# A change to a kernel

A Trainium2 kernel in Tile. Each change is traced through the code before it is run; then its result is given, and at the end why.

## The inputs

From the reference program:

~~~python
D_MODEL = 1024
BATCH = 1
SEQ = 512
DEPTH = 1
CHUNK = 64
Q_BLOCK = 128
N_MEM = 256
HEAD_DIM = 64
A_HEADS = 4
A_QK_DIM = HEAD_DIM
A_V_DIM = 2 * HEAD_DIM
B_HEADS = 8
B_DIM = HEAD_DIM
B_LEFT_CHUNKS = 8
B_BAND = B_LEFT_CHUNKS + 1
REL_CLIP = 128
C_HEADS = 4
C_DIM = 128
D_FF = 2816
ROPE_THETA = 10000.0
EPS = 1e-6
NEG = -1e30
N_BRANCH = 3
A_Q = A_HEADS * 2 * A_QK_DIM
A_V = A_HEADS * A_V_DIM
B_W = B_HEADS * B_DIM
C_W = C_HEADS * C_DIM
BRANCH_W = 512
IN_COLS = 2 * A_Q + A_V + 3 * B_W + C_W
kernel_name = "hybrid_streaming_diff_chunk_mem_layer"
_first_inputs = setup_inputs
_narrow_inputs = setup_inputs
~~~

The reference program's inputs, by name, type and shape:

~~~text
x: float32 [1, 512, 1024]
mem: float32 [1, 256, 1024]
ffn1_norm: float32 [1, 1024]
ffn1_wg: float32 [1, 1024, 2816]
ffn1_wu: float32 [1, 1024, 2816]
ffn1_wd: float32 [1, 2816, 1024]
mix_norm: float32 [1, 1024]
w_in: float32 [1, 1024, 3584]
a_q_norm: float32 [1, 64]
a_k_norm: float32 [1, 64]
a_lambda: float32 [1, 4, 64]
a_sub_norm: float32 [1, 128]
b_q_norm: float32 [1, 64]
b_k_norm: float32 [1, 64]
b_rel_bias: float32 [1, 8, 257]
mem_norm: float32 [1, 1024]
w_mem_kv: float32 [1, 1024, 1024]
c_q_norm: float32 [1, 128]
c_k_norm: float32 [1, 128]
w_gate: float32 [1, 1024, 3072]
b_gate: float32 [1, 3072]
w_branch: float32 [1, 3, 512, 1024]
w_out: float32 [1, 1024, 1024]
ffn2_norm: float32 [1, 1024]
ffn2_wg: float32 [1, 1024, 2816]
ffn2_wu: float32 [1, 1024, 2816]
ffn2_wd: float32 [1, 2816, 1024]
final_norm: float32 [1, 1024]
~~~

## The kernel

This version passes the check below. Parts that the changes do not touch are left out, as marked.

~~~python
import math
from contextlib import ExitStack
import numpy as np
import concourse.bass as bass
import concourse.tile as tile
from concourse import mybir
from concourse.masks import make_identity
from concourse._compat import with_exitstack
F32 = mybir.dt.float32
F32R = mybir.dt.float32r
AF = mybir.ActivationFunctionType
ALU = mybir.AluOpType
AX = mybir.AxisListType
PSUM = bass.MemoryType.PSUM
P = 128
D = 1024
S = 512
NT = S // P
ND = D // P
DFF = 2816
NF = DFF // P
NM = 256
NMT = NM // P
EPS = 1e-6
NEG = -1e30
AHEAD = 600
PLAN_C0 = "p2 c.qt p2 c.sc p2 f4 c.sc2 p3 f2 c.qt f2 c.pt f4 c.pv"
PLAN_C = "c.sc f1 p2 u.ot c.ot p2 u.pt c.sc2 p2 u.qt p3 c.qt f1 u.sc f1 c.pt f1 u.pv f1 c.pv"
PLAN_A = "c.sc p2 c.ot c.sc2 p3 u.pt p2 u.qt u.ot p2 c.pt f2 u.sc f1 u.pv c.pv f3"
PLAN_B = "p5 u.pt p2 u.qt u.ot p2 f1 u.sc f1 u.pv f4"
PLAN_END = "p2 u.ot p1 u.pt p1 u.qt f1 u.sc f1 u.pv"
WARM = 32
LAMBDA_INIT = 0.8 - 0.6 * math.exp(-0.3 * 0)
C_SCALE = 128 ** -0.5
@with_exitstack
def layer_kernel(ctx: ExitStack, tc: tile.TileContext, a: dict, out: bass.AP):
    nc = tc.nc
    base = ctx.enter_context(tc.tile_pool(name="base", bufs=1))
    pp = ctx.enter_context(tc.tile_pool(name="pp", bufs=1, space=PSUM, reuse_waits="tile"))
    BANKS = {"s": 2, "g": 2, "p": 1, "o": 1, "t": 2}
    def f32(ap):
        return ap.bitcast(F32)
    def bank(tag):
        return pp.tile([P, 512], F32, tag=tag, name="ps_" + tag, bufs=BANKS[tag])
    turn = [0]
    def pair():
        tags = (("s", "s"), ("g", "g"), ("p", "o"))[turn[0] % 3]
        turn[0] += 1
        return [bank(t) for t in tags]
    def buf4k(name):
        return base.tile([P, 1024], F32, tag="raw", name=name, bufs=5)
    def split(raw, hi, lo, engine=None):
        nc.scalar.copy(out=hi, in_=raw)
        (engine or nc.vector).tensor_tensor(out=lo, in0=raw, in1=f32(hi), op=ALU.subtract)
    norm_pool = [None]
    def scratch(name):
        if isinstance(norm_pool[0], list):
            parts = norm_pool[0]
            parts.append(parts.pop(0))
            return parts[-1]
        pool, tag, bufs = norm_pool[0]
        return pool.tile([P, 1024], F32, tag=tag, name=name, bufs=bufs)
    def load(src, n):
        raw = buf4k("wraw")[:, :n]
        dst = raw
        if len(src.shape) == 3:
            dst = raw.rearrange("p (a b) -> p a b", a=src.shape[1])
        nc.sync.dma_start(out=dst, in_=src)
        return raw
    def weight(src, n, pool=None, tags=("whi", "wlo"), bufs=4, raw=None, engine=None):
        if raw is None:
            raw = load(src, n)
        hi, lo = ((pool or base).tile([P, 1024], F32R, tag=t, name=t, bufs=bufs)[:, :n] for t in tags)
        split(raw, hi, lo, engine)
        return hi, lo
    def mm3(ps, st, mv, first, last):
        nc.tensor.matmul(ps, lhsT=st[0], rhs=mv[0], start=first, stop=False)
        nc.tensor.matmul(ps, lhsT=st[0], rhs=mv[1], start=False, stop=False)
        return nc.tensor.matmul(ps, lhsT=st[1], rhs=mv[0], start=False, stop=last)
    def tiny(name, n=8, bufs=4):
        return base.tile([P, 8], F32, tag="y_" + name, name=name, bufs=bufs)[:, :n]
    def rsqrt(ms, who=""):
        n = ms.shape[-1]
        rs = tiny("rs" + who, n)
        nc.gpsimd.tensor_tensor(out=rs, in0=ms, in1=mhalf[:, :n], op=ALU.pow)
        return rs
    def rsqrt_mean(ss, n, inv, who):
        ms = tiny("ms" + who, n)
        nc.vector.tensor_scalar(out=ms, in0=ss, scalar1=inv, scalar2=EPS, op0=ALU.mult, op1=ALU.add)
        return rsqrt(ms, who)
    def load_gain(name):
        g = scratch("gain")
        nc.sync.dma_start(out=g, in_=a[name].partition_broadcast(P))
        return g[:, :512], g[:, 512:]
    def square_half(src, dump, ss):
        nc.scalar.activation(out=dump, in_=src, func=AF.Square, scale=1.0 / 32.0, accum_out=ss)
    def norm_half(xn, src, rs, gain, dh):
        d = slice(dh * 512, dh * 512 + 512)
        nc.vector.scalar_tensor_tensor(out=xn[:, d], in0=src[:, d], scalar=rs, in1=gain[dh],
                                       op0=ALU.mult, op1=ALU.mult)
    def transpose_half(xn, hh, hl, t, dh):
        ps = bank("t")
        for k in range(4):
            c = (dh * 4 + k) * P
            nc.tensor.transpose(ps[:, k * P:(k + 1) * P], xn[:, c:c + P], ident)
        cols = slice(t * P, (t + 1) * P)
        split(ps.rearrange("p (k t) -> p k t", k=4), hh[:, dh * 4:dh * 4 + 4, cols], hl[:, dh * 4:dh * 4 + 4, cols])
    def norm_T(src, ss, gain, h, t):
        ms = tiny("ms", 1)
        nc.vector.tensor_scalar(out=ms, in0=ss[:, 0:1], scalar1=EPS, scalar2=ss[:, 1:2], op0=ALU.add, op1=ALU.add)
        rs = rsqrt(ms)
        xn = scratch("xn")
        for dh in range(2):
            norm_half(xn, src, rs, gain, dh)
            transpose_half(xn, h[0], h[1], t, dh)
    def rows_T(src, gain, h, t):
        ss = tiny("ss", 2)
        dump = scratch("sq")
        for dh in range(2):
            d = slice(dh * 512, dh * 512 + 512)
            square_half(src[:, d], dump[:, d], ss[:, dh:dh + 1])
        norm_T(src, ss, gain, h, t)
    def new_hT():
        hh = base.tile([P, ND, S], F32R, tag="hh", name="hh")
        hl = base.tile([P, ND, S], F32R, tag="hl", name="hl")
        return hh, hl
    memp = tc.tile_pool(name="memp", bufs=1, reuse_waits="tile")
    mem_pool = memp.__enter__()
    norm_pool[0] = (mem_pool, "norm", 3)
    x_dram = nc.dram_tensor("x_mid", (S, D), F32, kind="Internal").ap()
    x_sb = base.tile([P, NT, D], F32, tag="xy", name="x_sb")
    x_v = a["x"].rearrange("(t p) d -> p t d", p=P)
    w1_raw = []
    for t in range(NT):
        nc.sync.dma_start(out=x_sb[:, t, :], in_=x_v[:, t, :])
        if t == 0:
# ... lines 137 to 139 left out
    ident = base.tile([P, P], F32, name="ident")
    make_identity(nc, ident)
    identr = base.tile([P, P], F32R, name="identr")
    nc.vector.tensor_copy(out=identr, in_=ident)
    mhalf = base.tile([P, 8], F32, name="mhalf")
    nc.vector.memset(mhalf, -0.5)
    warm = bank("s")
    for _ in range(WARM):
        nc.tensor.transpose(warm[:, 0:P], ident, ident)
    def add_product(x_sb, stat, nk, w, scale, after=None, rest_tags=None, after_half=None):
        chunks = [(k, min(2, nk - k)) for k in range(0, nk, 2)]
        ntail = 3
        sss = {}
        for dh in range(2):
            d = slice(dh * 512, dh * 512 + 512)
            acc = pair() + pair()
            def chunk(c, *where):
                k0, n = c
                src = w[k0 * P:(k0 + n) * P, d].rearrange("(k p) d -> p k d", p=P)
                return weight(src, n * 512, *where)
            def mms(t, c, wc):
                k0, n = c
                for k in range(n):
                    mm3(acc[t], stat(k0 + k, t), (wc[0][:, k * 512:k * 512 + 512], wc[1][:, k * 512:k * 512 + 512]),
                        k0 + k == 0, k0 + k == nk - 1)
            for c in chunks[:-ntail]:
                wc = chunk(c)
                for t in range(NT):
                    mms(t, c, wc)
            where = [(base, rest_tags, 2)] * 2 + [()] if rest_tags else [()] * ntail
            rest = [(c, chunk(c, *wh)) for c, wh in zip(chunks[-ntail:], where)]
            for t in range(NT):
                for c, wc in rest:
                    mms(t, c, wc)
                nc.vector.scalar_tensor_tensor(out=x_sb[:, t, d], in0=acc[t], scalar=scale, in1=x_sb[:, t, d],
                                               op0=ALU.mult, op1=ALU.add)
                if after:
                    if dh == 0:
                        sss[t] = tiny("sst", 2)
                    square_half(x_sb[:, t, d], acc[t], sss[t][:, dh:dh + 1])
                    if dh == 1:
                        after(t, sss[t])
                    elif after_half:
                        after_half(t)
    def ffn(pre, x_sb, h, after, between=None, raws=None, after_half=None):
        w1 = a[pre + "_w1"]
        wd = a[pre + "_wd"]
        hh, hl = h
        nf = NF // 2
        with tc.tile_pool(name=pre, bufs=1, reuse_waits="tile") as fp:
            for half in range(2):
                f0 = half * nf
                gt = []
                def up_mm(ps, w, c0, c1):
                    for k in range(ND):
                        o = slice(k * P, (k + 1) * P)
                        mm3(ps[:, c0:c1], (w[0][:, o], w[1][:, o]), (hh[:, k, c0:c1], hl[:, k, c0:c1]),
                            k == 0, k == ND - 1)
                def finish(ps_g, ps_u):
                    sg = fp.tile([P, S], F32, tag="sg", name="sg", bufs=2)
                    nc.scalar.activation(out=sg, in_=ps_g, func=AF.Silu)
                    pr = fp.tile([P, S], F32, tag="pr", name="pr", bufs=2)
                    nc.vector.tensor_tensor(out=pr, in0=sg, in1=ps_u, op=ALU.mult)
                    gh = fp.tile([P, S], F32R, tag="gh", name="gh", bufs=nf)
                    gl = fp.tile([P, S], F32R, tag="gl", name="gl", bufs=nf)
                    split(pr, gh, gl)
                    gt.append((gh, gl))
                ft = 0
                while ft < nf:
                    group = 2 if half == 0 and ft == 0 else 1
                    ws, pss = [], []
                    for i in range(group):
                        if raws and half == 0 and ft + i == 0:
                            ws.append([weight(None, 1024, raw=r, engine=nc.gpsimd) for r in raws])
                        else:
                            ws.append([weight(w1[f0 + ft + i, j], 1024) for j in range(2)])
                        pss.append(pair())
                    for c0, c1 in [(0, 256), (256, 512)] if group == 2 else [(0, 512)]:
                        for i in range(group):
                            for j in range(2):
                                up_mm(pss[i][j], ws[i][j], c0, c1)
                    for i in range(group):
                        finish(*pss[i])
                    ft += group
                def stat(k, t):
                    return tuple(g[:, t * P:(t + 1) * P] for g in gt[k])
                add_product(x_sb, stat, nf, wd[f0 * P:(f0 + nf) * P, :], 0.5, after if half else None,
                            after_half=after_half if half else None)
                if half == 0 and between:
                    between()
    mT = [mem_pool.tile([P, ND, NM], F32R, name=n) for n in ("mh", "ml")]
    def mem_rows():
        gain = load_gain("mem_norm")
        for t in range(NMT):
            mt = scratch("mt")
            nc.sync.dma_start(out=mt, in_=a["mem"][t * P:(t + 1) * P, :])
            rows_T(mt, gain, mT, t)
    h1 = new_hT()
    for t in range(NT):
        rows_T(x_sb[:, t, :], gain1, h1, t)
    mix_in = {}
    def row_mix(t, ss):
        if t == 0:
            mix_in["g"] = load_gain("mix_norm")
            mix_in["h"] = new_hT()
        norm_T(x_sb[:, t, :], ss, mix_in["g"], mix_in["h"], t)
        nc.sync.dma_start(out=x_dram[t * P:(t + 1) * P, :], in_=x_sb[:, t, :])
    ffn("ffn1", x_sb, h1, row_mix, between=mem_rows, raws=w1_raw)
    h2 = mix_in["h"]
    def heads(ap, n):
        return ap.rearrange("p (h d) -> p h d", h=n)
    def rows_product(acc, actT, w, c0, **where):
        for c in range(4):
            wc = weight(w[c * 256:(c + 1) * 256, c0:c0 + 512].rearrange("(k p) n -> p k n", p=P), 1024, **where)
            for t, ps in enumerate(acc):
                for j in range(2):
                    k, o = 2 * c + j, slice(j * 512, j * 512 + 512)
                    mm3(ps, tuple(m[:, k, t * P:(t + 1) * P] for m in actT), (wc[0][:, o], wc[1][:, o]),
                        k == 0, k == ND - 1)
        return acc
    def head_norm(src, dst, sq):
        nh, hd = src.shape[1], src.shape[2]
        nc.scalar.activation(out=sq, in_=src, func=AF.Square)
        ss = tiny("hss", nh)
        nc.vector.tensor_reduce(out=ss, in_=sq, axis=AX.X, op=ALU.add)
        rs = rsqrt_mean(ss, nh, 1.0 / hd, "h")
        nc.vector.tensor_tensor(out=dst, in0=src, in1=rs.unsqueeze(2).broadcast_to([P, nh, hd]), op=ALU.mult)
    def norm4(ps, yn, sq, gain):
        head_norm(heads(ps, 4), heads(yn, 4), heads(sq, 4))
        v = heads(yn, 4)
        nc.vector.tensor_tensor(out=v, in0=v, in1=gain.unsqueeze(1).broadcast_to([P, 4, 128]), op=ALU.mult)
        return yn
    def heads_T(yn, dst, cols):
        ps = bank("t")
        for h in range(4):
            nc.tensor.transpose(ps[:, h * P:(h + 1) * P], yn[:, h * P:(h + 1) * P], ident)
        split(heads(ps, 4), dst[0][:, :, cols], dst[1][:, :, cols])
    mem_w = dict(pool=mem_pool, tags=("mwh", "mwl"), bufs=2)
    gck, gcq = (mem_pool.tile([P, P], F32, name="gc" + n) for n in "kq")
    for g, n in ((gck, "k"), (gcq, "q")):
        nc.sync.dma_start(out=g, in_=a[f"c_{n}_norm"].partition_broadcast(P))
    mkT = [base.tile([P, 4, NM], F32R, tag="w4", name=n, bufs=2) for n in ("mkh", "mkl")]
    mk_ps = rows_product([bank("s") for _ in range(NMT)], mT, a["w_mem_kv"], 0, **mem_w)
    for t in range(NMT):
        yn = mem_pool.tile([P, 512], F32, tag="mk", name="mk", bufs=3)
        sq = mem_pool.tile([P, 512], F32, tag="mk", name="mksq", bufs=3)
        heads_T(norm4(mk_ps[t], yn, sq, gck), mkT, slice(t * P, (t + 1) * P))
    cq_ps = rows_product([bank(t) for t in ("p", "g", "g", "o")], h2, a["w_in"], 3072)
    y_sb = base.tile([P, ND, S], F32, tag="xy", name="y_sb")
    c_rows = y_sb[:, ND - NT:, :]
    for t in range(NT):
        sq = mem_pool.tile([P, 512], F32, tag="mk", name="cqsq", bufs=3)
        norm4(cq_ps[t], c_rows[:, t, :], sq, gcq)
    lam = mem_pool.tile([P, 512], F32, tag="mk", name="lam", bufs=3)
# ... lines 294 to 297 left out
    le = base.tile([P, 4], F32, name="le")
# ... lines 299 to 301 left out
    nc.vector.tensor_scalar(out=nlam, in0=le[:, 1:2], scalar1=-LAMBDA_INIT, scalar2=le[:, 0:1],
                            op0=ALU.add, op1=ALU.subtract)
    mv_ps = rows_product([bank("s") for _ in range(NMT)], mT, a["w_mem_kv"], 512, **mem_w)
    mv = base.tile([P, NMT, 512], F32, tag="kx", name="mv", bufs=2)
    for t in range(NMT):
        nc.scalar.copy(out=mv[:, t, :], in_=mv_ps[t])
    memp.__exit__(None, None, None)
    norm_pool[0] = (base, "raw", 5)
    mix = tc.tile_pool(name="mix", bufs=1, reuse_waits="tile")
    mp = mix.__enter__()
    def bcast(name, src, n):
        g = mp.tile([P, n], F32, name=name)
        nc.sync.dma_start(out=g, in_=src.partition_broadcast(P))
        return g
    gsub = bcast("gsub", a["a_sub_norm"], 128)
    nc.vector.tensor_scalar(out=gsub, in0=gsub, scalar1=1.0 - LAMBDA_INIT, scalar2=None, op0=ALU.mult)
    gb = mp.tile([P, 2, 64], F32, name="gb")
    ga = mp.tile([P, 2, 64], F32, name="ga")
    for g, pre in ((ga, "a"), (gb, "b")):
# ... lines 321 to 323 left out
    cg = mp.tile([P, NT, 2, 64], F32, name="cg")
    sg = mp.tile([P, NT, 2, 64], F32, name="sg")
# ... lines 326 to 335 left out
    hb = mp.tile([P, 24], F32, name="hb")
# ... lines 337 to 339 left out
    def p_tile(name):
        return mp.tile([P, 512], F32, tag="p", name=name, bufs=4)
    def pT_tile(name):
        return mp.tile([P, 512], F32, tag="pT", name=name, bufs=2)
    def proj_rows(ps, chunks, t, n):
        cols = slice(t * P, (t + 1) * P)
        for k in range(ND):
            w = chunks[k // 2]
            o = slice((k % 2) * n, (k % 2) * n + n)
            mm3(ps[:, :n], (h2[0][:, k, cols], h2[1][:, k, cols]), (w[0][:, o], w[1][:, o]), k == 0, k == ND - 1)
            yield
    def new_oT(name):
        return (mp.tile([P, 4, S], F32R, tag="oh", name=name + "h", bufs=2),
                mp.tile([P, 4, S], F32R, tag="ol", name=name + "l", bufs=2))
    def p_transposed(pt, n):
        ps = bank("t")
        for j in range(n):
            nc.tensor.transpose(ps[:, j * P:(j + 1) * P], pt[:, j * P:(j + 1) * P], ident)
        pT = pT_tile("pT")
        nc.scalar.copy(out=pT[:, :n * P], in_=ps[:, :n * P])
        return pT
    class MemStep:
        def __init__(self, i):
            self.i = i
            self.qs = slice(i * P, (i + 1) * P)
        def qt(self):
            self.cq = [mp.tile([P, 4, P], F32R, tag="gt", name=n, bufs=2) for n in ("cqh", "cql")]
            heads_T(c_rows[:, self.i, :], self.cq, slice(0, P))
        def sc(self):
            self.sum = tiny("csum", 4)
            self.pts = []
            self.scores(0)
        def sc2(self):
            self.scores(1)
# ... lines 374 to 388 left out
        def pt(self):
            self.pT = [p_transposed(pt, 4) for pt in self.pts]
        def pv(self):
            self.o = bank("s")
            for hp, pT in enumerate(self.pT):
                for j in range(4):
                    h, m = 2 * hp + j // NMT, j % NMT
                    hs = slice(h * P, (h + 1) * P)
                    nc.tensor.matmul(self.o[:, hs], lhsT=pT[:, j * P:(j + 1) * P], rhs=mv[:, m, hs],
                                     start=m == 0, stop=m == NMT - 1)
            nc.vector.reciprocal(out=self.sum, in_=self.sum)
            self.ot_sb = c_rows[:, self.i, :]
            nc.vector.tensor_tensor(out=heads(self.ot_sb, 4), in0=heads(self.o, 4),
                                    in1=self.sum.unsqueeze(2).broadcast_to([P, 4, P]), op=ALU.mult)
        def ot(self):
            ps = bank("t")
            for h in range(4):
                nc.tensor.transpose(ps[:, h * P:(h + 1) * P], self.ot_sb[:, h * P:(h + 1) * P], ident)
            split(heads(ps, 4), oc[0][:, :, self.qs], oc[1][:, :, self.qs])
    class Unit:
        def __init__(self, u):
            self.u, self.isa = u, u < 4
            self.ws = None
        def start(self):
            self.ws = [weight(a["w_u"][self.u, c], 768) for c in range(4)]
            self.qk = mp.tile([P, 4, S], F32R, tag="qk", name="qk", bufs=2)
            self.kx = base.tile([P, 2, S], F32R, tag="kx", name="kx", bufs=2)
            self.v = mp.tile([P, NT, P], F32, tag="vt", name="vt", bufs=2)
            if not self.isa:
                self.wb = base.tile([P, 2, 512], F32, tag="w4", name="wb", bufs=2)
                for c in range(2):
                    nc.sync.dma_start(out=self.wb[:, c, :], in_=a["relb"][(self.u - 4) * 2 + c])
                nc.gpsimd.memset(self.wb[0:64, :, 448:512], NEG)
    class UnitStep:
        def __init__(self, unit, i):
            self.un, self.i = unit, i
            self.qs = slice(i * P, (i + 1) * P)
        def proj(self):
# ... lines 427 to 431 left out
            with tc.high_priority(offset=AHEAD):
                x = heads(ps[:, 0:256], 4)
                sq = mp.tile([P, 4, 64], F32, tag="squ", name="squ", bufs=2)
# ... lines 435 to 439 left out
                y2 = mp.tile([P, 4, 64], F32, tag="y2", name="y2", bufs=2)
                xq, y2q = (v.rearrange("p (g c) d -> p g c d", g=2) for v in (x, y2))
                def rep(tab):
                    return tab.unsqueeze(2).broadcast_to([P, 2, 2, tab.shape[-1]])
                if un.isa:
                    yb = mp.tile([P, 4, 64], F32, tag="yb", name="yb", bufs=2)
# ... lines 446 to 455 left out
                hl = mp.tile([P, 4, 3, 64], F32R, tag="hl3", name="hl3", bufs=2)
# ... lines 457 to 505 left out
        def pt(self):
            self.pT = [p_transposed(pt, self.i + 1) for pt in self.pts]
        def pv(self):
# ... lines 509 to 515 left out
            self.ot_sb = ot = mp.tile([P, P], F32, tag="ot", name="ot", bufs=3)
# ... lines 517 to 526 left out
        def ot(self):
            un = self.un
            ps = self.o[:, P:2 * P]
            nc.tensor.transpose(ps, self.ot_sb, ident)
            split(ps, *(v[:, un.u % 4, self.qs] for v in oTs[un.u // 4]))
    def weight_blocks(src):
        for c in range(src.shape[0]):
            raw = load(src[c], 768)
            hi = mp.tile([P, 768], F32R, tag="fh", name="fh", bufs=2)
            lo = mp.tile([P, 768], F32R, tag="fl", name="fl", bufs=2)
            split(raw, hi, lo)
            for j in range(6):
                yield hi[:, j * P:(j + 1) * P], lo[:, j * P:(j + 1) * P]
    def gate(n, d, ws, dst):
        ps = bank("g")
        for k in range(ND):
            mm3(ps, next(ws), (h2[0][:, k, :], h2[1][:, k, :]), k == 0, k == ND - 1)
            if k == ND - 1:
                nc.scalar.activation(out=dst, in_=ps, func=AF.Tanh, scale=0.5, bias=hb[:, n * ND + d:n * ND + d + 1])
            yield
    def branch(d, ws, oT, g, first, done):
        ps = bank("g")
        for k in range(4):
            mm3(ps, next(ws), tuple(v[:, k, :] for v in oT), k == 0, k == 3)
            if k == 3:
                y = y_sb[:, d, :]
                nc.vector.scalar_tensor_tensor(out=g, in0=g, scalar=1.0, in1=ps, op0=ALU.add, op1=ALU.mult)
                if not first:
                    nc.gpsimd.tensor_tensor(out=y, in0=y, in1=g, op=ALU.add)
                if done:
                    done(d)
            yield
    def gates_first(n):
        ws = weight_blocks(a["w_gf"])
        for d in range(ND):
            yield from gate(n, d, ws, y_sb[:, d, :])
        for d in range(ND):
            yield from branch(d, ws, oc, y_sb[:, d, :], True, None)
    def gate_pieces(n, done=None):
        ws = weight_blocks(a["w_gb"][n])
        for d0 in range(0, ND, 2):
            gts = [mp.tile([P, S], F32, tag="gt", name="gt", bufs=2) for _ in range(2)]
            for j, gt in enumerate(gts):
                yield from gate(n, d0 + j, ws, gt)
            for j, gt in enumerate(gts):
                yield from branch(d0 + j, ws, oTs[n], gt, False, done)
    def advance(gen, n):
        for _ in range(n):
            next(gen, None)
# ... lines 576 to 580 left out
    def due(kind, stage):
        most = 1 if stage == "qt" and kind == "c" else NT
        steps = todo[kind, stage][:most]
        del todo[kind, stage][:most]
        for st in steps:
            with tc.high_priority(offset=AHEAD):
                getattr(st, stage)()
            if stage in nxt[kind]:
                todo[kind, nxt[kind][stage]].append(st)
    def born(kind, step):
        todo[kind, "qt"].append(step)
    def run(step, plan):
        work = {"p": step.proj() if step else fill, "f": fill}
        for item in plan.split():
            if "." in item:
                due(*item.split("."))
            else:
                advance(work[item[0]], int(item[1:]))
        if step:
            born("u", step)
    yT = []
    def y_done(d):
        if d == 0:
            yT.append(new_oT("y"))
        if d == 4:
            yT.append([mp.tile([P, 4, S], F32R, tag="qk", name=n, bufs=2) for n in ("yh", "yl")])
        yh, yl = (v[:, d % 4, :] for v in yT[d // 4])
        nc.scalar.mul(out=yh, in_=y_sb[:, d, :], mul=0.5)
        nc.vector.scalar_tensor_tensor(out=yl, in0=y_sb[:, d, :], scalar=0.5, in1=f32(yh),
                                       op0=ALU.mult, op1=ALU.subtract)
    def fillers():
        yield from gates_first(2)
        yield from gate_pieces(0)
        yield from gate_pieces(1, y_done)
    with tc.manual_schedule(engines={mybir.EngineType.PE}):
# ... lines 616 to 618 left out
        for u in range(8):
            un = Unit(u)
            for i in range(NT):
                if u in (0, 4) and i == 2:
                    oTs.append(new_oT("o" + "ab"[u // 4]))
                run(UnitStep(un, i), (PLAN_C0 if i == 0 else PLAN_C) if u == 0 else PLAN_A if u < 4 else PLAN_B)
        for _ in range(3):
            run(None, PLAN_END)
        for _ in fill:
            pass
    x_sb = base.tile([P, NT, D], F32, tag="xy", name="x_sb")
    for t in range(NT):
        nc.sync.dma_start(out=x_sb[:, t, :], in_=x_dram[t * P:(t + 1) * P, :])
    ffn_in = {}
    def row_ffn(t, ss):
        if t == 0:
            parts = [mp.tile([P, NT, 512], F32, tag=tag, name="norms", bufs=2) for tag in ("oh", "ol")]
            parts = [v.rearrange("p a b -> p (a b)")[:, o:o + 1024] for v in parts for o in (0, 1024)]
            norm_pool[0] = parts[:1]
            ffn_in["g"] = load_gain("ffn2_norm")
            norm_pool[0] = parts[1:]
            ffn_in["h"] = new_hT()
        norm_T(x_sb[:, t, :], ss, ffn_in["g"], ffn_in["h"], t)
    add_product(x_sb, lambda k, t: tuple(v[:, k % 4, t * P:(t + 1) * P] for v in yT[k // 4]), ND, a["w_out"], 1.0,
                row_ffn, rest_tags=("kx", "w4"))
    norm_pool[0] = (base, "raw", 5)
    mix.__exit__(None, None, None)
    gf = []
    def row_half(t):
        if t == 0:
            gf.extend(load_gain("final_norm"))
        v = x_sb[:, t, :512]
        nc.gpsimd.tensor_tensor(out=v, in0=v, in1=gf[0], op=ALU.mult)
    def row_out(t, ss):
        ms = tiny("ms", 1)
        nc.vector.tensor_scalar(out=ms, in0=ss[:, 0:1], scalar1=EPS, scalar2=ss[:, 1:2], op0=ALU.add, op1=ALU.add)
        rs = rsqrt(ms)
        xn = scratch("xn")
        nc.scalar.mul(out=xn[:, :512], in_=x_sb[:, t, :512], mul=rs)
        nc.sync.dma_start(out=out[t * P:(t + 1) * P, :512], in_=xn[:, :512])
        norm_half(xn, x_sb[:, t, :], rs, gf, 1)
        nc.scalar.dma_start(out=out[t * P:(t + 1) * P, 512:], in_=xn[:, 512:])
    ffn("ffn2", x_sb, ffn_in["h"], row_out, after_half=row_half)
def _rope_table():
    half = 32
    inv = np.float32(10000.0) ** (-np.arange(half, dtype=np.float32) / np.float32(half))
    ang = np.arange(S, dtype=np.float32)[:, None] * inv.astype(np.float32)[None, :]
    c, s = np.cos(ang).astype(np.float32), np.sin(ang).astype(np.float32)
    return np.ascontiguousarray(np.stack([np.concatenate([c, c], 1), np.concatenate([-s, s], 1)], 1))
def _layout(inputs):
# ... lines 669 to 674 left out
        r[k] = c(f[k][0])
    for pre in ("ffn1", "ffn2"):
        w = np.stack([f[pre + "_wg"][0], f[pre + "_wu"][0]])
        w = w.reshape(2, ND, P, NF, P).transpose(3, 0, 2, 1, 4)
        r[pre + "_w1"] = c(w).reshape(NF, 2, P, ND * P)
    w = f["w_in"][0][:, :3072].reshape(4, 2, P, 2, 3, 4, P)
    w = w.transpose(3, 5, 0, 2, 1, 4, 6)
    r["w_u"] = c(w).reshape(8, 4, P, 768)
    w = f["w_gate"][0].reshape(ND, P, 3, ND, P).transpose(2, 3, 1, 0, 4)
    b = f["w_branch"][0].reshape(3, 4, P, ND, P).transpose(0, 3, 2, 1, 4)
# ... lines 685 to 692 left out
def kernel(**inputs):
# ... lines 694 to 697 left out
    for name, v in _layout(inputs).items():
        arrays[f"in_{name}"] = v
        aps[name] = nc.dram_tensor(f"in_{name}", v.shape, mybir.dt.from_np(v.dtype), kind="ExternalInput").ap()
    out = nc.dram_tensor("out", (S, D), F32, kind="ExternalOutput").ap()
# ... lines 702 to 706 left out
~~~

## The check

Each version is built for the chip and then run in the instruction-level simulator with its race detector on. The run must end, and the outputs must be finite and agree with the reference within bounds. A version can fail by a data race, a semaphore race, a deadlock, NaN or inf, wrong values, a read of memory that it has not written, or a refusal by the build. The simulator fills memory that was never written with NaN and refuses most reads of bytes that still belong to an earlier tile. Tile gives a tile its slot at its first write; tiles of one tag take their slots in the order in which the code first writes them, while other ready work may be reordered; a deadlock over slots is found when the kernel is built.

## Change 1, to the kernel above

~~~diff
--- before.py
+++ after.py
@@ -30,6 +30,8 @@
 PLAN_B = "p5 u.pt p2 u.qt u.ot p2 f1 u.sc f1 u.pv f4"
 PLAN_END = "p2 u.ot p1 u.pt p1 u.qt f1 u.sc f1 u.pv"
 WARM = 32
+CHUNKS = (4, 6, 6, 6)
+HS = S // 2
 LAMBDA_INIT = 0.8 - 0.6 * math.exp(-0.3 * 0)
 C_SCALE = 128 ** -0.5
 @with_exitstack
@@ -48,7 +50,7 @@
         turn[0] += 1
         return [bank(t) for t in tags]
     def buf4k(name):
-        return base.tile([P, 1024], F32, tag="raw", name=name, bufs=5)
+        return base.tile([P, 1024], F32, tag="raw", name=name, bufs=6)
     def split(raw, hi, lo, engine=None):
         nc.scalar.copy(out=hi, in_=raw)
         (engine or nc.vector).tensor_tensor(out=lo, in0=raw, in1=f32(hi), op=ALU.subtract)
@@ -113,20 +115,69 @@
         for dh in range(2):
             norm_half(xn, src, rs, gain, dh)
             transpose_half(xn, h[0], h[1], t, dh)
-    def rows_T(src, gain, h, t):
+    def right_pool(name):
+        return tc.tile_pool(name=name, bufs=1, side="right", reuse_waits="tile")
+    def new_M(pool):
+        mh, ml = (pool.tile([P, 7, 4, HS], F32R, name=n) for n in ("mhi", "mlo"))
+        return {i: (mh[:, i - 1], ml[:, i - 1]) for i in range(1, 8)}
+    quarters = [0]
+    def quarter():
+        quarters[0] += 1
+        return base.tile([P, 1024], F32, tag=("w4", "kx")[quarters[0] % 2], name="quarter", bufs=2)
+    def k4(ap):
+        return ap.rearrange("p (k t) -> p k t", k=4)
+    class Operands:
+        def __init__(self, M, raw):
+            self.M, self.raw = M, raw
+        def rows(self, src, ss, gain, t):
+            ms = tiny("ms", 1)
+            nc.vector.tensor_scalar(out=ms, in0=ss[:, 0:1], scalar1=EPS, scalar2=ss[:, 1:2], op0=ALU.add, op1=ALU.add)
+            rs = rsqrt(ms)
+            xn = scratch("xn")
+            for dh in range(2):
+                norm_half(xn, src, rs, gain, dh)
+                ps = bank("t")
+                for k in range(4):
+                    c = (dh * 4 + k) * P
+                    nc.tensor.transpose(ps[:, k * P:(k + 1) * P], xn[:, c:c + P], ident)
+                nc.scalar.copy(out=self.raw[dh][:, :, t * P:(t + 1) * P], in_=k4(ps))
+            self.combine(t)
+        def combine(self, t):
+            M, (r0, r1) = self.M, self.raw
+            sub = nc.vector.tensor_tensor
+            cols, first = slice(t * P, (t + 1) * P), slice(t % 2 * P, (t % 2 + 1) * P)
+            def part(i, raw, c):
+                split(raw, M[i][0][:, :, c], M[i][1][:, :, c])
+            if t < 2:
+                part(1, r0[:, :, cols], cols)
+                part(2, r1[:, :, cols], cols)
+                return
+            if t == 2:
+                self.t1, self.t2 = k4(quarter()), k4(quarter())
+            t1, t2 = self.t1, self.t2
+            sub(out=t1[:, :, first], in0=r0[:, :, cols], in1=r0[:, :, first], op=ALU.subtract)
+            sub(out=t2[:, :, first], in0=r1[:, :, cols], in1=t1[:, :, first], op=ALU.subtract)
+            part(6, t2[:, :, first], first)
+            if t == 3:
+                lo, hi = slice(0, HS), slice(HS, S)
+                split(t1, *M[5])
+                t3, t4 = k4(quarter()), k4(quarter())
+                sub(out=t3, in0=r1[:, :, hi], in1=r0[:, :, hi], op=ALU.subtract)
+                split(t3, *M[7])
+                sub(out=t4, in0=r1[:, :, lo], in1=t2, op=ALU.subtract)
+                split(t4, *M[4])
+                split(r1[:, :, hi], *M[3])
+    def squares(src):
         ss = tiny("ss", 2)
         dump = scratch("sq")
         for dh in range(2):
             d = slice(dh * 512, dh * 512 + 512)
             square_half(src[:, d], dump[:, d], ss[:, dh:dh + 1])
-        norm_T(src, ss, gain, h, t)
-    def new_hT():
-        hh = base.tile([P, ND, S], F32R, tag="hh", name="hh")
-        hl = base.tile([P, ND, S], F32R, tag="hl", name="hl")
-        return hh, hl
+        return ss
+    Mp = right_pool("M1")
+    M1 = new_M(Mp.__enter__())
     memp = tc.tile_pool(name="memp", bufs=1, reuse_waits="tile")
-    mem_pool = memp.__enter__()
-    norm_pool[0] = (mem_pool, "norm", 3)
+    norm_pool[0] = (memp.__enter__(), "norm", 3)
     x_dram = nc.dram_tensor("x_mid", (S, D), F32, kind="Internal").ap()
     x_sb = base.tile([P, NT, D], F32, tag="xy", name="x_sb")
     x_v = a["x"].rearrange("(t p) d -> p t d", p=P)
@@ -146,10 +197,21 @@
     warm = bank("s")
     for _ in range(WARM):
         nc.tensor.transpose(warm[:, 0:P], ident, ident)
-    def add_product(x_sb, stat, nk, w, scale, after=None, rest_tags=None, after_half=None):
-        chunks = [(k, min(2, nk - k)) for k in range(0, nk, 2)]
+    def add_rows(x_sb, acc, t, dh, scale, after=None, after_half=None, sss={}):
+        d = slice(dh * 512, dh * 512 + 512)
+        nc.vector.scalar_tensor_tensor(out=x_sb[:, t, d], in0=acc, scalar=scale, in1=x_sb[:, t, d],
+                                       op0=ALU.mult, op1=ALU.add)
+        if after:
+            if dh == 0:
+                sss[t] = tiny("sst", 2)
+            square_half(x_sb[:, t, d], acc, sss[t][:, dh:dh + 1])
+            if dh == 1:
+                after(t, sss[t])
+            elif after_half:
+                after_half(t)
+    def add_product(x_sb, stat, nk, w, scale, after, rest_tags):
+        chunks = [(k, 2) for k in range(0, nk, 2)]
         ntail = 3
-        sss = {}
         for dh in range(2):
             d = slice(dh * 512, dh * 512 + 512)
             acc = pair() + pair()
@@ -166,86 +228,217 @@
                 wc = chunk(c)
                 for t in range(NT):
                     mms(t, c, wc)
-            where = [(base, rest_tags, 2)] * 2 + [()] if rest_tags else [()] * ntail
+            where = [(base, rest_tags, 2)] * 2 + [()]
             rest = [(c, chunk(c, *wh)) for c, wh in zip(chunks[-ntail:], where)]
             for t in range(NT):
                 for c, wc in rest:
                     mms(t, c, wc)
-                nc.vector.scalar_tensor_tensor(out=x_sb[:, t, d], in0=acc[t], scalar=scale, in1=x_sb[:, t, d],
-                                               op0=ALU.mult, op1=ALU.add)
-                if after:
-                    if dh == 0:
-                        sss[t] = tiny("sst", 2)
-                    square_half(x_sb[:, t, d], acc[t], sss[t][:, dh:dh + 1])
-                    if dh == 1:
-                        after(t, sss[t])
-                    elif after_half:
-                        after_half(t)
-    def ffn(pre, x_sb, h, after, between=None, raws=None, after_half=None):
+                add_rows(x_sb, acc[t], t, dh, scale, after)
+    class Job:
+        def __init__(self, prep, run, blocks=1):
+            self.prep, self.run, self.blocks = prep, run, blocks
+    def run_jobs(jobs, ring):
+        made = alive = 0
+        for n, job in enumerate(jobs):
+            while made < len(jobs) and (made <= n or alive + jobs[made].blocks <= ring):
+                alive += jobs[made].blocks
+                jobs[made].got = jobs[made].prep() if jobs[made].prep else None
+                made += 1
+            with tc.manual_schedule(engines={mybir.EngineType.PE}):
+                job.run(job.got)
+            alive -= job.blocks
+    def ffn(pre, x_sb, M, fp, after, raws=None, before_last=None, after_half=None):
         w1 = a[pre + "_w1"]
         wd = a[pre + "_wd"]
-        hh, hl = h
-        nf = NF // 2
-        with tc.tile_pool(name=pre, bufs=1, reuse_waits="tile") as fp:
-            for half in range(2):
-                f0 = half * nf
-                gt = []
-                def up_mm(ps, w, c0, c1):
-                    for k in range(ND):
-                        o = slice(k * P, (k + 1) * P)
-                        mm3(ps[:, c0:c1], (w[0][:, o], w[1][:, o]), (hh[:, k, c0:c1], hl[:, k, c0:c1]),
-                            k == 0, k == ND - 1)
-                def finish(ps_g, ps_u):
-                    sg = fp.tile([P, S], F32, tag="sg", name="sg", bufs=2)
-                    nc.scalar.activation(out=sg, in_=ps_g, func=AF.Silu)
-                    pr = fp.tile([P, S], F32, tag="pr", name="pr", bufs=2)
-                    nc.vector.tensor_tensor(out=pr, in0=sg, in1=ps_u, op=ALU.mult)
-                    gh = fp.tile([P, S], F32R, tag="gh", name="gh", bufs=nf)
-                    gl = fp.tile([P, S], F32R, tag="gl", name="gl", bufs=nf)
-                    split(pr, gh, gl)
-                    gt.append((gh, gl))
-                ft = 0
-                while ft < nf:
-                    group = 2 if half == 0 and ft == 0 else 1
-                    ws, pss = [], []
-                    for i in range(group):
-                        if raws and half == 0 and ft + i == 0:
-                            ws.append([weight(None, 1024, raw=r, engine=nc.gpsimd) for r in raws])
-                        else:
-                            ws.append([weight(w1[f0 + ft + i, j], 1024) for j in range(2)])
-                        pss.append(pair())
-                    for c0, c1 in [(0, 256), (256, 512)] if group == 2 else [(0, 512)]:
-                        for i in range(group):
-                            for j in range(2):
-                                up_mm(pss[i][j], ws[i][j], c0, c1)
-                    for i in range(group):
-                        finish(*pss[i])
-                    ft += group
-                def stat(k, t):
-                    return tuple(g[:, t * P:(t + 1) * P] for g in gt[k])
-                add_product(x_sb, stat, nf, wd[f0 * P:(f0 + nf) * P, :], 0.5, after if half else None,
-                            after_half=after_half if half else None)
-                if half == 0 and between:
-                    between()
-    mT = [mem_pool.tile([P, ND, NM], F32R, name=n) for n in ("mh", "ml")]
+        RING = 6
+        spot = [0]
+        def block(raw):
+            spot[0] += 1
+            if spot[0] % RING < 4:
+                return weight(None, 1024, raw=raw)
+            return weight(None, 1024, fp, ("fhi", "flo"), RING - 4, raw=raw)
+        def mm7(ps, blk, m, first):
+            for j in range(2):
+                c = slice(j * HS, (j + 1) * HS)
+                for k in range(4):
+                    o = slice((j * 4 + k) * P, (j * 4 + k + 1) * P)
+                    st, mv = tuple(w[:, o] for w in blk), tuple(v[:, k, :] for v in M[m])
+                    for n, (x, y) in enumerate(((st[0], mv[0]), (st[0], mv[1]), (st[1], mv[0]))):
+                        nc.tensor.matmul(ps[:, c], lhsT=x, rhs=y, start=first and j + k + n == 0,
+                                         stop=k == 3 and n == 2, skip_group_check=True)
+        class Item:
+            def __init__(self, ft, G, g0, raws):
+                self.ft, self.G, self.g0 = ft, G, g0
+                self.raws = list(raws or [])
+                self.pr = [None, None]
+            def raw(self, i):
+                while len(self.raws) <= i:
+                    n = len(self.raws)
+                    self.raws.append(load(w1[self.ft + n // 2, n % 2], 1024))
+                return self.raws[i]
+            def prep(self, p):
+                add = nc.vector.tensor_tensor
+                if p == 1:
+                    return block(self.raw(0))
+                if p == 2:
+                    return block(self.raw(1))
+                if p == 6:
+                    self.s1, self.s2 = quarter(), quarter()
+                    add(out=self.s1, in0=self.raw(2), in1=self.raw(3), op=ALU.add)
+                    add(out=self.s2, in0=self.s1, in1=self.raw(0), op=ALU.subtract)
+                    return block(self.s2)
+                if p == 5:
+                    got = block(self.s1)
+                    self.s4 = quarter()
+                    add(out=self.s4, in0=self.raw(1), in1=self.s2, op=ALU.subtract)
+                    return got
+                if p == 7:
+                    s3 = quarter()
+                    add(out=s3, in0=self.raw(0), in1=self.raw(2), op=ALU.subtract)
+                    return block(s3)
+                if p == 4:
+                    return block(self.raw(3))
+                return block(self.s4)
+            def snap(self):
+                v = fp.tile([P, 512], F32, tag="snap", name="snap", bufs=3)
+                nc.scalar.copy(out=v, in_=self.y)
+                return v
+            def plus(self, ps, v):
+                c = fp.tile([P, 512], F32, tag="cc", name="cc", bufs=3)
+                nc.vector.tensor_tensor(out=c, in0=ps, in1=v, op=ALU.add)
+                return c
+            def gated(self, c, f, th):
+                if self.pr[f] is None:
+                    self.pr[f] = fp.tile([P, S], F32, tag="pr", name="pr", bufs=3)
+                    self.n = 0
+                sg = fp.tile([P, HS], F32, tag="sg", name="sg", bufs=2)
+                nc.scalar.activation(out=sg, in_=c[:, :HS], func=AF.Silu)
+                pr, cols = self.pr[f], slice(th * HS, (th + 1) * HS)
+                nc.vector.tensor_tensor(out=pr[:, cols], in0=sg, in1=c[:, HS:], op=ALU.mult)
+            def done(self, f):
+                split(self.pr[f], *(v[:, self.g0 + f, :] for v in self.G))
+            def run(self, p, blk):
+                if p == 1:
+                    self.y = bank("s")
+                    mm7(self.y, blk, 1, True)
+                    self.p1 = self.snap()
+                elif p == 2:
+                    x = bank("g")
+                    mm7(x, blk, 2, True)
+                    self.gated(self.plus(x, self.p1), 0, 0)
+                elif p == 6:
+                    mm7(self.y, blk, 6, False)
+                    self.u2 = self.snap()
+                elif p == 5:
+                    self.z = bank("p" if self.ft // 2 % 2 else "o")
+                    mm7(self.z, blk, 5, True)
+                elif p == 7:
+                    mm7(self.y, blk, 7, False)
+                    self.u3 = self.snap()
+                    self.gated(self.plus(self.z, self.u3), 1, 1)
+                elif p == 4:
+                    mm7(self.y, blk, 4, False)
+                    self.gated(self.y, 1, 0)
+                    self.done(1)
+                else:
+                    mm7(self.z, blk, 3, False)
+                    self.gated(self.plus(self.z, self.u2), 0, 1)
+                    self.done(0)
+        def product(item, p):
+            return Job(lambda: item.prep(p), lambda blk: item.run(p, blk))
+        ft = 0
+        for n, nf in enumerate(CHUNKS):
+            last = n == len(CHUNKS) - 1
+            G = [fp.tile([P, 6, S], F32R, tag=t, name=t) for t in ("gh", "gl")]
+            items = [Item(ft + i, G, i, raws if ft + i == 0 else None) for i in range(0, nf, 2)]
+            w = wd[ft * P:(ft + nf) * P, :]
+            order = []
+            if ft == 0:
+                order += [(items[0], 1), (items[0], 2), (items[1], 1), (items[1], 2)]
+            else:
+                order += [(items[0], 1), (items[0], 2)]
+            for i, item in enumerate(items):
+                order += [(item, 6), (item, 5), (item, 7)]
+                if i + 1 < len(items) and not (ft == 0 and i == 0):
+                    order += [(items[i + 1], 1)]
+                if ft == 0 and i == 0:
+                    order += [(item, 4), (item, 3)]
+                elif i + 1 < len(items):
+                    order += [(item, 4), (item, 3), (items[i + 1], 2)]
+            jobs = [product(*o) for o in order]
+            end = [product(items[-1], 4), product(items[-1], 3)]
+            z, other = ("p", "o") if (ft + nf) // 2 % 2 == 0 else ("o", "p")
+            for dh in range(2):
+                d = slice(dh * 512, dh * 512 + 512)
+                acc = []
+                def chunk(k, d=d):
+                    return weight_block(w[k * P:(k + 2) * P, d].rearrange("(k p) d -> p k d", p=P))
+                def weight_block(src):
+                    return block(load(src, 1024))
+                def mms(t, k0, wc, acc, G=G, nf=nf):
+                    for k in range(k0, k0 + 2):
+                        o = slice((k - k0) * 512, (k - k0) * 512 + 512)
+                        mm3(acc[t], tuple(g[:, k, t * P:(t + 1) * P] for g in G), (wc[0][:, o], wc[1][:, o]),
+                            k == 0, k == nf - 1)
+                def banks(acc, dh=dh, z=z, other=other):
+                    acc.extend(bank(t) for t in (("g", "g", "s", other) if dh == 0 else ("s", z, "g", "g")))
+                if dh == 0 or not last:
+                    def run(wc, k, acc=acc, mms=mms, banks=banks, nf=nf, dh=dh, last=last):
+                        if k == 0:
+                            banks(acc)
+                        for t in range(NT):
+                            mms(t, k, wc, acc)
+                            if k == nf - 2:
+                                add_rows(x_sb, acc[t], t, dh, 0.5, after if last else None, after_half)
+                    for k in range(0, nf, 2):
+                        jobs.append(Job(lambda k=k, chunk=chunk: chunk(k), lambda wc, k=k, run=run: run(wc, k)))
+                        if dh == 0 and k == 0:
+                            jobs += end
+                else:
+                    run_jobs(jobs, RING)
+                    jobs = []
+                    if before_last:
+                        before_last()
+                    banks(acc)
+                    ws = [chunk(k) for k in range(0, nf, 2)]
+                    for t in range(NT):
+                        for i, wc in enumerate(ws):
+                            mms(t, 2 * i, wc, acc)
+                        add_rows(x_sb, acc[t], t, dh, 0.5, after)
+            run_jobs(jobs, RING)
+            ft += nf
+    def new_G_as_raw(fp):
+        return [fp.tile([P, 6, S], F32R, tag=t, name=t).bitcast(F32)[:, 0:4, :] for t in ("gh", "gl")]
+    fpool = tc.tile_pool(name="ffn1", bufs=1, reuse_waits="tile")
+    fp = fpool.__enter__()
+    ops = Operands(M1, new_G_as_raw(fp))
+    for t in range(NT):
+        ops.rows(x_sb[:, t, :], squares(x_sb[:, t, :]), gain1, t)
+    mix_in = {}
     def mem_rows():
+        Mp.__exit__(None, None, None)
+        mix_in["h2p"] = right_pool("h2p")
+        p = mix_in["h2p"].__enter__()
+        mix_in["h"] = tuple(p.tile([P, ND, S], F32R, name=n) for n in ("hh", "hl"))
+        mix_in["mTp"] = right_pool("mTp")
+        p = mix_in["mTp"].__enter__()
+        mix_in["mT"] = [p.tile([P, ND, NM], F32R, name=n) for n in ("mh", "ml")]
         gain = load_gain("mem_norm")
         for t in range(NMT):
             mt = scratch("mt")
             nc.sync.dma_start(out=mt, in_=a["mem"][t * P:(t + 1) * P, :])
-            rows_T(mt, gain, mT, t)
-    h1 = new_hT()
-    for t in range(NT):
-        rows_T(x_sb[:, t, :], gain1, h1, t)
-    mix_in = {}
+            norm_T(mt, squares(mt), gain, mix_in["mT"], t)
     def row_mix(t, ss):
         if t == 0:
             mix_in["g"] = load_gain("mix_norm")
-            mix_in["h"] = new_hT()
         norm_T(x_sb[:, t, :], ss, mix_in["g"], mix_in["h"], t)
         nc.sync.dma_start(out=x_dram[t * P:(t + 1) * P, :], in_=x_sb[:, t, :])
-    ffn("ffn1", x_sb, h1, row_mix, between=mem_rows, raws=w1_raw)
-    h2 = mix_in["h"]
+    ffn("ffn1", x_sb, M1, fp, row_mix, raws=w1_raw, before_last=mem_rows)
+    h2, mT = mix_in["h"], mix_in["mT"]
+    fpool.__exit__(None, None, None)
+    memp.__exit__(None, None, None)
+    memp = tc.tile_pool(name="memw", bufs=1, reuse_waits="tile")
+    mem_pool = memp.__enter__()
     def heads(ap, n):
         return ap.rearrange("p (h d) -> p h d", h=n)
     def rows_product(acc, actT, w, c0, **where):
@@ -306,7 +499,10 @@
     for t in range(NMT):
         nc.scalar.copy(out=mv[:, t, :], in_=mv_ps[t])
     memp.__exit__(None, None, None)
-    norm_pool[0] = (base, "raw", 5)
+    mix_in["mTp"].__exit__(None, None, None)
+    norm_pool[0] = (base, "raw", 6)
+    mix_o = tc.tile_pool(name="mixo", bufs=1, reuse_waits="tile")
+    mo = mix_o.__enter__()
     mix = tc.tile_pool(name="mix", bufs=1, reuse_waits="tile")
     mp = mix.__enter__()
     def bcast(name, src, n):
@@ -349,8 +545,8 @@
             mm3(ps[:, :n], (h2[0][:, k, cols], h2[1][:, k, cols]), (w[0][:, o], w[1][:, o]), k == 0, k == ND - 1)
             yield
     def new_oT(name):
-        return (mp.tile([P, 4, S], F32R, tag="oh", name=name + "h", bufs=2),
-                mp.tile([P, 4, S], F32R, tag="ol", name=name + "l", bufs=2))
+        return (mo.tile([P, 4, S], F32R, tag="oh", name=name + "h", bufs=2),
+                mo.tile([P, 4, S], F32R, tag="ol", name=name + "l", bufs=2))
     def p_transposed(pt, n):
         ps = bank("t")
         for j in range(n):
@@ -411,7 +607,7 @@
             self.ws = None
         def start(self):
             self.ws = [weight(a["w_u"][self.u, c], 768) for c in range(4)]
-            self.qk = mp.tile([P, 4, S], F32R, tag="qk", name="qk", bufs=2)
+            self.qk = mo.tile([P, 4, S], F32R, tag="qk", name="qk", bufs=2)
             self.kx = base.tile([P, 2, S], F32R, tag="kx", name="kx", bufs=2)
             self.v = mp.tile([P, NT, P], F32, tag="vt", name="vt", bufs=2)
             if not self.isa:
@@ -603,7 +799,7 @@
         if d == 0:
             yT.append(new_oT("y"))
         if d == 4:
-            yT.append([mp.tile([P, 4, S], F32R, tag="qk", name=n, bufs=2) for n in ("yh", "yl")])
+            yT.append([mo.tile([P, 4, S], F32R, tag="qk", name=n, bufs=2) for n in ("yh", "yl")])
         yh, yl = (v[:, d % 4, :] for v in yT[d // 4])
         nc.scalar.mul(out=yh, in_=y_sb[:, d, :], mul=0.5)
         nc.vector.scalar_tensor_tensor(out=yl, in0=y_sb[:, d, :], scalar=0.5, in1=f32(yh),
@@ -626,23 +822,32 @@
             run(None, PLAN_END)
         for _ in fill:
             pass
+    mix.__exit__(None, None, None)
+    mix_in["h2p"].__exit__(None, None, None)
+    Mp = right_pool("M2")
+    rawp = right_pool("raw2")
+    M2 = new_M(Mp.__enter__())
+    rp = rawp.__enter__()
+    ops = Operands(M2, [rp.tile([P, 4, S], F32, name=n) for n in ("raw0", "raw1")])
     x_sb = base.tile([P, NT, D], F32, tag="xy", name="x_sb")
     for t in range(NT):
         nc.sync.dma_start(out=x_sb[:, t, :], in_=x_dram[t * P:(t + 1) * P, :])
     ffn_in = {}
     def row_ffn(t, ss):
         if t == 0:
-            parts = [mp.tile([P, NT, 512], F32, tag=tag, name="norms", bufs=2) for tag in ("oh", "ol")]
+            parts = [mo.tile([P, NT, 512], F32, tag=tag, name="norms", bufs=2) for tag in ("oh", "ol")]
             parts = [v.rearrange("p a b -> p (a b)")[:, o:o + 1024] for v in parts for o in (0, 1024)]
             norm_pool[0] = parts[:1]
             ffn_in["g"] = load_gain("ffn2_norm")
             norm_pool[0] = parts[1:]
-            ffn_in["h"] = new_hT()
-        norm_T(x_sb[:, t, :], ss, ffn_in["g"], ffn_in["h"], t)
+        ops.rows(x_sb[:, t, :], ss, ffn_in["g"], t)
     add_product(x_sb, lambda k, t: tuple(v[:, k % 4, t * P:(t + 1) * P] for v in yT[k // 4]), ND, a["w_out"], 1.0,
-                row_ffn, rest_tags=("kx", "w4"))
-    norm_pool[0] = (base, "raw", 5)
-    mix.__exit__(None, None, None)
+                row_ffn, ("kx", "w4"))
+    norm_pool[0] = (base, "raw", 6)
+    rawp.__exit__(None, None, None)
+    mix_o.__exit__(None, None, None)
+    fpool = tc.tile_pool(name="ffn2", bufs=1, reuse_waits="tile")
+    fp = fpool.__enter__()
     gf = []
     def row_half(t):
         if t == 0:
@@ -658,7 +863,9 @@
         nc.sync.dma_start(out=out[t * P:(t + 1) * P, :512], in_=xn[:, :512])
         norm_half(xn, x_sb[:, t, :], rs, gf, 1)
         nc.scalar.dma_start(out=out[t * P:(t + 1) * P, 512:], in_=xn[:, 512:])
-    ffn("ffn2", x_sb, ffn_in["h"], row_out, after_half=row_half)
+    ffn("ffn2", x_sb, M2, fp, row_out, after_half=row_half)
+    fpool.__exit__(None, None, None)
+    Mp.__exit__(None, None, None)
 def _rope_table():
     half = 32
     inv = np.float32(10000.0) ** (-np.arange(half, dtype=np.float32) / np.float32(half))
@@ -675,7 +882,7 @@
         r[k] = c(f[k][0])
     for pre in ("ffn1", "ffn2"):
         w = np.stack([f[pre + "_wg"][0], f[pre + "_wu"][0]])
-        w = w.reshape(2, ND, P, NF, P).transpose(3, 0, 2, 1, 4)
+        w = w.reshape(2, 2, 4, P, NF, P).transpose(4, 1, 3, 0, 2, 5)
         r[pre + "_w1"] = c(w).reshape(NF, 2, P, ND * P)
     w = f["w_in"][0][:, :3072].reshape(4, 2, P, 2, 3, 4, P)
     w = w.transpose(3, 5, 0, 2, 1, 4, 6)
~~~

### Trace

1. The hunks, in order.
- Constants: `CHUNKS`, `HS`; `raw` goes from 5 to 6 slots.
- `rows_T` and `new_hT` are replaced by `Operands`, `quarter` (tags `kx`/`w4`), `new_M`, right-side pools and `squares`.
- `add_rows` is split out of `add_product`.
- `Job`/`run_jobs` and a new `ffn` with seven products per two f tiles; banks `s`, `g`, `p`, `o`; tags `fhi`, `flo`, `snap`, `cc`, `pr`, `sg`, `gh`, `gl`.
- `mem_rows` and `row_mix` move to right pools; `memp` is closed and `memw` opened.
- `mix` is split, with `oh`, `ol`, `qk` in `mixo`.
- M2 and `raw2` for ffn2; `_layout` reorders w1.

2. Does the layout match? `reshape(2, 2, 4, P, NF, P)` gives (gate/up, k half, k, p, f, c). `transpose(4, 1, 3, 0, 2, 5)` gives (f, k half, p, gate/up, k, c). `mm7` slices at `(j * 4 + k) * P`, which is gate/up, then k. `raw(n)` loads `w1[ft + n // 2, n % 2]`: A11, A12, A21, A22. The lines that fill `w1_raw` are left out and unchanged.

3. Is the algebra right? S1=A21+A22, S2=S1-A11, S3=A11-A21, S4=A12-S2. T1=B12-B11, T2=B22-T1, T3=B22-B12, and `t4` = B21-T2, the negated Winograd T4. y runs P1, +P6 (`u2`), +P7 (`u3`), +A22·t4, which is C21: `gated(self.y, 1, 0)`. z=P5, with u3 is C22 (f1, th1); z+P3 with u2 is C12 (f0, th1). P1+P2 is C11 (f0, th0). All four outputs are right, signs included.

4. Are M and its inputs written in full? t=0,1 write columns 0..127 and 128..255 of M1 and M2. t=2 writes the first half of t1, t2 and M6; t=3 the second half. M5, M7, M4, M3 follow at t=3 from complete `r0`, `r1`, t1 and t2. Every column of `[P, 4, 256]` has a writer before the matmuls.

5. Do the written-bits hold? `mm7` sets start only at j=k=n=0 of a first product. The Trainium skill, on PSUM, says start clears the bits of the whole 2 KiB bank in the written quadrants, and clear bits overwrite. So columns 256..511 overwrite at j=1,k=0 and then add. Products 6, 7, 4 (y) and 3 (z) have `first=False` and add everywhere. Snapshots between them do not change bits. Each open y, z and x has its own bank, so no second start clears it.

6. Can the banks lock up? Chunk 0: y0 and y1 take both `s`; items 0 and 1 have z in `o` and `p`. Product 3 of item 0 frees `o`, product 4 frees an `s`. The first down job takes g, g, s and `other`="o", because (0+4)//2=2 is even; y1 and z="p" stay for `end`. dh=1 takes y1's `s`, `p`, and g, g freed by dh=0. Next chunk, item ft=4: 4//2=2, tag `o`, released. Last item ft=20: 10 is even, `o`; (16+6)//2=11 is odd, z="o". These agree.

7. Can the weight ring lock up? `spot % 6 < 4` sends 1,2,3,6 to `whi/wlo` (4 slots) and 4,5 to `fhi/flo` (2 slots). At job n, `run_jobs` prepares at most n+5, which reuses the slot of n-1, whose matmuls are already emitted. The PE order fixed within each job never needs a later block first.

8. Raw slots: chunk 0 loads item 0's 0,1, item 1's 0,1, then item 0's 2,3: six live, `bufs=6`. Item 1's raw 2 comes at its product 6, after item 0's product 7 has read raw 0. In chunks of six, the next item adds raw 0 while raw 3 waits for product 4. No holder needs a seventh.

9. Quarters: per item s1 kx, s2 w4, s4 kx, s3 w4. s4 is read at preparation 3, before the next item's s1 and s4. For the last item, `jobs += end` after k==0 still prepares 3. `pr`: chunk 0 holds pr0_0, pr0_1, pr1_0; the fourth comes after item 0 finishes. `snap` holds at most u2, u3, or u2 with the next P1. Neither ring waits on its own future.

10. Is G read early? The first down job uses k=0,1, written by item 0's `done`. k=nf-2 and nf-1 come from the last item, finished by `end` before the second down job. Chunk 0 reads only 0..3 of six rows. The raw view of G is an earlier tile of the tag, read by `combine`; the next tile's first write waits for it.

11. `quarter` against `rest_tags=("kx", "w4")`: at dh=1 two tail weights hold all four slots until t=3's matmuls, while t1 and t2 are requested after t=2. Is that a cycle? Those matmuls need only acc[3], `yT` and the weights, and `add_product` is outside `manual_schedule`. The t=2 transposes precede `combine` and do not need t1. Ready matmuls of t=3 run, the slots free, t1 is written.

12. Pools and names. Right: M1 exits, then h2p, mTp; mTp exits, h2p exits after mix; M2, raw2; raw2 exits, M2 last. Left: memp, ffn1 exit in reverse; mixo, mix exit in reverse. M1's last product ends before `before_last`. After `mix` closes, `yT` and `norms` live in `mo`. `scratch` is not called in the printed lines between the exit of memp and the reset. Closures bind k, run, chunk, G, nf; jobs finish before `w` changes.

13. Space. ffn1: base 88 KiB plus about 2.4, M1 56, norm 12, fp 24+16+6+6+6+2=60: about 218.4 KiB. The skill names about 208 usable of 224. But the passing kernel's printed mix tags (101,472 B) and base (about 118 KiB) already make about 217.5 KiB, so its limit is above 208; the constructor lines are left out. The new mix phase grows by the 4,096 B raw slot: 92,352+32,768+101,472=226,592 B against 229,376, leaving at most 2,784 B for tags in omitted lines. The total cannot be closed; this is the main doubt.

14. Operand legality: `plus` reads one PSUM operand and `gated` at most one on the Vector engine; GpSimd gets SBUF only; the matmul operands in the new `ffn` are F32R written by split. `sss={}` is shared but every t is refilled at dh=0.

15. Weighing: no certain fault was found. The riskiest new access is t1/t2 taking slots held by the tail weights, closed by t=3's matmuls not depending on them. The remaining risk is a build refusal for mix-phase space. The forecast is a pass.

Verdict before the run: it passes the check (chance of passing: 77 in 100).

### Result

The version passed the check. It also gave the right result on a Trainium2 chip.

## Why change 1 passed

A near version deadlocked:

~~~text
DeadlockException: Deadlock detected!
Tile wraw_275 (needed by I-276, InstDMACopy from kernel.py::70) is waiting for a slot of tag 'raw' of pool 'base' (bufs=5); all of that tag's slots are held by wraw_259, wraw_265, wraw_273, wraw_74, wraw_77.
Tile ps_t_3922 (needed by I-3923, InstMatmult from kernel.py::107) is waiting for a slot of tag 't' of pool 'pp' (bufs=2); all of that tag's slots are held by ps_t_3895, ps_t_3903.
If the tiles on a line above must be live at the same time, raise bufs= for their tag or give some of them another tag.
  line 909, in kernel: with tile.TileContext(nc, schedule_with_timeline_sim=True) as tc:
~~~

From that version to this one:

~~~diff
--- before.py
+++ after.py
@@ -51,5 +51,5 @@
         return [bank(t) for t in tags]
     def buf4k(name):
-        return base.tile([P, 1024], F32, tag="raw", name=name, bufs=5)
+        return base.tile([P, 1024], F32, tag="raw", name=name, bufs=6)
     def split(raw, hi, lo, engine=None):
         nc.scalar.copy(out=hi, in_=raw)
@@ -501,5 +501,5 @@
     memp.__exit__(None, None, None)
     mix_in["mTp"].__exit__(None, None, None)
-    norm_pool[0] = (base, "raw", 5)
+    norm_pool[0] = (base, "raw", 6)
     mix_o = tc.tile_pool(name="mixo", bufs=1, reuse_waits="tile")
     mo = mix_o.__enter__()
@@ -844,5 +844,5 @@
     add_product(x_sb, lambda k, t: tuple(v[:, k % 4, t * P:(t + 1) * P] for v in yT[k // 4]), ND, a["w_out"], 1.0,
                 row_ffn, ("kx", "w4"))
-    norm_pool[0] = (base, "raw", 5)
+    norm_pool[0] = (base, "raw", 6)
     rawp.__exit__(None, None, None)
     mix_o.__exit__(None, None, None)
~~~

The tightest place is the `raw` ring in the four-tile chunk that opens `ffn`. Its order is products 1 and 2 of item 0, 1 and 2 of item 1, then 6, 5, 7 of item 0. Preparing product 6 first adds `self.raw(2)` and `self.raw(3)`. By then `raw(0)` and `raw(1)` of both items are loaded and still needed. `raw(0)` is read again for `s2` and `s3`, and `raw(1)` for `s4`. That makes 2 + 2 + 2 = 6 live tiles, and `bufs=6` holds them.

The near version had `bufs=5`. Its message shows `wraw_275` waiting while `wraw_74`, `wraw_77`, `wraw_259`, `wraw_265` and `wraw_273` hold every slot. Likely these are item 0's two early loads, item 1's two and item 0's `raw(2)`, with `wraw_275` as its `raw(3)`. No slot can free: `s1` needs `raw(3)`, `s2` needs `s1`, and `s4`, item 0's last read of `raw(1)`, needs `s2`. Item 1's later reads come behind these.

The `ps_t_3922` line is likely downstream. The counts in the two `norm_pool` lines only keep `scratch` at the ring's size. The rule comes from the message and from Tile's slot behaviour: tiles live together need as many slots. The deadlock stopped the build, so that version gave no program.

The trace in hindsight. Step 8 decided it: it counted "six live" against `bufs=6`, the very count the near version breaks, though of the later reads it named only product 7's of `raw(0)`, not those for `s2` and `s4`. Step 15 ranked t1/t2 as the riskiest access instead; that place closes as step 11 says.

Step 13's "92,352" is not reproduced. 88 KiB is 90,112 B, and the printed small base tiles add 2,112 B, giving 92,224 and a mix sum of 226,464. The extra 128 B would have to lie in left-out lines. Its "about 2.4" KiB of small base tiles does not fit either: 92,352 B leaves 2,240 B, about 2.2 KiB, and the printed tiles come to about 2.1 KiB. On the printed lines, its 218.4 and 217.5 KiB would be about 218.1 and 217.2. Its mix figure of 101,472 recounts correctly.

The result settles step 13's space doubt and, for this run, the layout and signs of steps 2 and 3. Step 2 rested partly on left-out `w1_raw` lines, step 13 on left-out tags.

To carry over. When a change forms new operands from several loaded tiles, list for each load its last read in the order the code issues them, and compare the peak number live, interleaved items included, with that tag's `bufs`.
